# A change to a kernel

A Trainium2 kernel in Tile. Each change is traced through the code before it is run; then its result is given, and at the end why.

## The inputs

From the reference program:

~~~python
D_MODEL = 1024
BATCH = 1
SEQ = 256
DEPTH = 2
N_MIXERS = 4
HEAD_DIM = 64
N_HEADS = D_MODEL // HEAD_DIM
ROT_DIM = HEAD_DIM // 4
ROPE_THETA = 500000.0
Q_BLOCK = 128
DIL_CONFIGS = ((128, 1), (512, 4), (2048, 16))
N_HEADS_DIL = 8
DIL_GROUP_WIDTH = N_HEADS_DIL * HEAD_DIM
DIL_IN_WIDTH = len(DIL_CONFIGS) * 3 * DIL_GROUP_WIDTH
IDX_HEADS = 8
IDX_DIM = 64
TOPK_TOKENS = 256
DSA_IN_WIDTH = 3 * D_MODEL + IDX_HEADS * IDX_DIM + IDX_DIM + IDX_HEADS
MOBA_BLOCK = 256
MOBA_TOPK = 3
MOBA_Q_CHUNK = 32
D_FF = 4 * D_MODEL
PLE_DIM = 256
EPS = 1e-6
GRID_W = 64
CTX_LEN = 256
ROPE_THETA_2 = 10000.0
N_MOD = 6
MLA_HEADS = 8
MLA_NOPE = 64
MLA_ROPE = 32
MLA_V = 64
MLA_Q_RANK = 384
MLA_KV_RANK = 256
POOL_WINDOWS = (2, 4, 8, 16)
POOL_WIDTH = 512
POOL_GROUP = POOL_WIDTH // len(POOL_WINDOWS)
MIX0_IN = MLA_Q_RANK + MLA_KV_RANK + MLA_ROPE + POOL_WIDTH
MIX0_OUT = MLA_HEADS * MLA_V + POOL_WIDTH
GQA_HEADS = 8
GQA_KV_HEADS = 2
GQA_HEAD_DIM = 128
D_FF_2 = 2816
CONV_W = 3
def setup_inputs(seed=0):
    out = dict(first_inputs(seed))
    for name, value in second_inputs(seed + 1).items():
        if name != "x":
            out[name + "_2"] = value
    return out
def setup_inputs(seed=0):
    import zlib
    import numpy as np
    out = dict(_drawn_inputs(seed))
    spreads = {}
    factors = {'g_ple': 7.303,
     'ctx_2': 2.94,
     'b_mod_2': 2.848,
     'mla_g_q_2': 8.0,
     'mla_g_kv_2': 8.0,
     'pool_scale_2': 6.97,
     'gqa_g_q_2': 8.0,
     'gqa_g_k_2': 8.0,
     'ffn_conv_b_2': 8.0}
    for name, (base, spread) in spreads.items():
        noise = np.random.default_rng([zlib.crc32(name.encode()), seed]).standard_normal(out[name].shape)
        drawn = base * np.exp(spread * noise) if base else spread * noise
        out[name] = __import__('jax').numpy.asarray(drawn.astype(out[name].dtype))
    for name, factor in factors.items():
        out[name] = (out[name] * factor).astype(out[name].dtype)
    return out
~~~

## The kernel

This version passes the check below. Parts that the changes do not touch are left out, as marked.

~~~python
# ... lines 1 to 4 stand in the diff
from concourse import mybir
from concourse._compat import with_exitstack
F32 = mybir.dt.float32
F32R = mybir.dt.float32r
BF16 = mybir.dt.bfloat16
I32 = mybir.dt.int32
AF = mybir.ActivationFunctionType
ALU = mybir.AluOpType
AX = mybir.AxisListType
PSUM = bass.MemoryType.PSUM
DRAM = bass.MemoryType.DRAM
D = 1024
T = 256
KC = D // 128
FF1 = 4096
# ... lines 20 to 25 left out
FILL = dict(sb1=5.0, sb2=1.25, sb3=0.5, sb_end=6.0, sbd=6.0, sbm=0.8, m0=1.0, mix0=8.5, mix1=8.5, f1c=1.6,
            f1d=8.0, post0=9.6, post1=12.0, dp0=5.6, dp1=8.0, ple0=10.0, ple1=10.0, dl0=3.38, dl1=7.65, dl2=2.4,
            dl3=3.0, dl4=3.82, dl_end=4.0, dlm=1.0, dd=0.0, mp=1.05, ma=1.5, dm=10.2, f2=15.0, f2m=1.5, f2c=1.68,
            pre2=8.5, gq0=0.24, gq1=1.75)
DIL = ((128, 1), (512, 4), (2048, 16))
C_ID, C_NU, C_NO, C_SB, C_D0, C_D1 = 0, 128, 256, 384, 768, 1152
C_IF, C_A, C_C1, C_S1, C_ONE, C_END = 1920, 1928, 1992, 2248, 2376, 2380
def shape_constants():
    p = np.arange(128)
    c = np.zeros((128, C_END), np.float32)
    c[:, C_ID:C_ID + 128] = np.eye(128)
# ... lines 37 to 41 left out
    for g, (window, dil) in enumerate(DIL):
# ... lines 43 to 54 left out
    ca, sa = axial(32)
# ... lines 56 to 58 left out
    c[:, C_A:C_A + 32] = pack(ca)
# ... lines 60 to 66 left out
    for g, w in enumerate(POOL_WINDOWS):
# ... lines 68 to 73 left out
def pi_parts(m):
# ... lines 75 to 77 left out
    for _ in range(2):
# ... lines 79 to 81 left out
        parts.append(float(v))
        rest -= v
    parts.append(float(np.float32(rest)))
    return float(np.float32(1.0 / two_pi)), parts
@with_exitstack
def two_block_kernel(ctx: ExitStack, tc: tile.TileContext, a: dict, out: bass.AP, dbg=None):
    nc = tc.nc
    dbg = dbg or {}
    act, vec, gp, pe = nc.scalar, nc.vector, nc.gpsimd, nc.tensor
    const = ctx.enter_context(tc.tile_pool(name="const", bufs=1))
    wsp = ctx.enter_context(tc.tile_pool(name="wsp", bufs=4))
    whp = ctx.enter_context(tc.tile_pool(name="whp", bufs=4))
    mainp = ctx.enter_context(tc.tile_pool(name="mainp", bufs=8))
    tmpp = ctx.enter_context(tc.tile_pool(name="tmpp", bufs=2))
    rowp = ctx.enter_context(tc.tile_pool(name="rowp", bufs=2))
    smallp = ctx.enter_context(tc.tile_pool(name="smallp", bufs=8))
    fillp = ctx.enter_context(tc.tile_pool(name="fillp", bufs=1))
    dramp = ctx.enter_context(tc.tile_pool(name="dramp", bufs=1, space=DRAM))
    accp = ctx.enter_context(tc.tile_pool(name="accp", bufs=2, space=PSUM))
    mmp = ctx.enter_context(tc.tile_pool(name="mmp", bufs=2, space=PSUM))
    fxp = ctx.enter_context(tc.tile_pool(name="fxp", bufs=2, space=PSUM))
    def acc2():
        return accp.tile([128, 1024], F32, tag="acc", name="acc")
    def mm1():
        return mmp.tile([128, 512], F32, tag="mm", name="mm")
    def fx1():
        return fxp.tile([128, 512], F32, tag="fx", name="fx")
    def small(n=1):
        return smallp.tile([128, 16], F32, tag="s", name="s")[:, 0:n]
    def f32(x):
        return x.bitcast(F32)
    def save(name, t):
        if name in dbg:
            nc.sync.dma_start(out=dbg[name].rearrange("(t p) d -> p t d", p=128), in_=t)
    ident = const.tile([128, 128], F32, name="ident")
# ... lines 117 to 139 left out
        return wsp.tile([128, 1024], F32, tag="ws", name="ws")
    def wload(parts, n):
        st = stage()
        o = 0
        for src, shape in parts:
            w = int(np.prod(shape))
            dst = st[:, o:o + w]
            if len(shape) == 2:
                dst = dst.rearrange("p (x y) -> p x y", x=shape[0])
            nc.sync.dma_start(out=dst, in_=src)
            o += w
        h = whp.tile([128, 1024], F32R, tag="wh", name="wh")
        l = whp.tile([128, 1024], F32R, tag="wl", name="wl")
        for c in range(0, n, 512):
            s = slice(c, min(c + 512, n))
            act.copy(out=h[:, s], in_=st[:, s])
            vec.tensor_sub(out=l[:, s], in0=st[:, s], in1=f32(h[:, s]))
        return h[:, 0:n], l[:, 0:n]
    def rows_of(w, kc0, kn, c0, cn):
        return w[kc0 * 128:(kc0 + kn) * 128, c0:c0 + cn].rearrange("(k p) c -> p k c", p=128)
# ... lines 160 to 169 stand in the diff
    def row(src):
        t = rowp.tile([128, 1024], F32, tag="row", name="row")
        n = src.shape[-1]
        nc.sync.dma_start(out=t[:, 0:n], in_=src.partition_broadcast(128))
        return t[:, 0:n]
    def tmp(shape=(128, 1024)):
        n = int(np.prod(shape[1:]))
        return tmpp.tile([128, 1024], F32, tag="t4", name="t4")[:, 0:n]
    def rstd_of(ss, n, w):
        v = small(w)
        vec.tensor_scalar(out=v, in0=ss, scalar1=1.0 / n, scalar2=EPS, op0=ALU.mult, op1=ALU.add)
        r = small(w)
        gp.tensor_tensor(out=r, in0=v, in1=neghalf.to_broadcast([128, w]), op=ALU.pow)
        return r
    def rstd(src, n):
        j = tmpp.tile([128, 1024], BF16, tag="junk", name="junk", bufs=1)
        ss = small()
        act.activation(out=j[:, 0:n], in_=src, func=AF.Square, accum_out=ss)
        return rstd_of(ss, n, 1)
    def flip_group(src, grp, tt, bank):
        th, tl = grp
        cn = th.shape[1]
        ps = bank()
        for j in range(cn):
            pe.transpose(ps[:, j * 128:(j + 1) * 128], src[:, j * 128:(j + 1) * 128], ident)
        pv = ps[:, 0:cn * 128].rearrange("p (c t) -> p c t", c=cn)
        put_split(th[:, :, tt * 128:(tt + 1) * 128], tl[:, :, tt * 128:(tt + 1) * 128], pv)
    def to_T(src, f, tt, bank):
        c0 = 0
        for grp in f.groups:
# ... lines 200 to 221 stand in the diff
            per = 2 if paired else 4
            for c0 in range(0, n, per):
                cn = min(per, n - c0)
                if paired:
                    t = alloc([128, 2, cn, T], F32R, name)
                    th, tl = t[:, 0], t[:, 1]
                else:
                    th = alloc([128, cn, T], F32R, name + "h")
                    tl = alloc([128, cn, T], F32R, name + "l")
                self.groups.append((th, tl))
                for c in range(cn):
                    self.H.append(th[:, c, :])
                    self.L.append(tl[:, c, :])
        def put(self, c, src):
            put_split(self.H[c], self.L[c], src)
    def m4(shape, dt, name):
        return mainp.tile(shape, dt, tag="m4", name=name)
    def c4(shape, dt, name):
        return fillp.tile(shape, dt, tag="c4", name=name, bufs=11)
# ... lines 241 to 251 stand in the diff
        i = 0
        while i < n:
            m = 2 if i == n - 2 else 1
            kcs = order[i:i + m]
            tok_blocks(y, [(u.H[k], u.L[k]) for k in kcs], [wblock(w, k, 1, 0, 1024) for k in kcs],
                       i == 0, i + m == n)
            i += m
        return y
    queues = {"ctx": [], "mod": [], "main": []}
    credit = {"ctx": 0.0, "mod": 0.0, "main": 0.0}
    open_banks = {"ctx": False, "mod": False, "main": False}
    rival = {"ctx": "mod", "mod": "ctx"}
    ctx_ok = [True]
    dense = [0.0]
    def fill_step(q):
        try:
            w = next(queues[q][0])
            open_banks[q] = w < 0
            credit[q] -= abs(w)
        except StopIteration:
            open_banks[q] = False
            queues[q].pop(0)
            if q == "mod":
                credit[q] = 0.0
    def clean(q):
        while open_banks[q]:
            fill_step(q)
    def fill(n, q="ctx"):
        if q in rival:
            clean(rival[q])
        credit[q] += n
        while credit[q] > 0 and queues[q]:
            fill_step(q)
        if not queues[q]:
            credit[q] = 0.0
    def drain(g, q="ctx"):
        while g in queues[q]:
            fill(1 - credit[q], q)
    def drain_main():
        while queues["main"]:
            fill_step("main")
        credit["main"] = 0.0
    def until_dense(n):
        clean("mod")
# ... lines 296 to 301 stand in the diff
        elif ctx_ok[0]:
            fill(n)
# ... lines 304 to 312 stand in the diff
    gp.memset(sel[:, 0:1], 1.0)
    def setup_masks():
        st = stage()
        nc.sync.dma_start(out=st[:, 0:640], in_=ca[:, C_NU:C_NU + 640])
        vec.tensor_copy(out=ident_b, in_=ident)
        vec.tensor_copy(out=nu, in_=st[:, 0:128])
        vec.tensor_copy(out=no, in_=st[:, 128:256])
        vec.tensor_copy(out=sbm, in_=st[:, 256:640])
    def setup_cond():
        cr = tmp((128, 128))
        nc.sync.dma_start(out=cr[0:8, :], in_=a["c_2"].rearrange("b (k p) -> (b k) p", p=128))
        nc.sync.dma_start(out=cr[8:16, :], in_=a["c_ctx_2"].rearrange("(k p) -> k p", p=128))
        ps = fx1()
        pe.transpose(ps[:, 0:16], cr[0:16, :], ident[0:16, 0:16])
        gp.memset(cst, 0.0)
        act.activation(out=cst[:, :, 0:2], in_=ps[:, 0:16].rearrange("p (r k) -> p k r", r=2), func=AF.Silu)
    def setup_later():
        nc.sync.dma_start(out=misc, in_=ca[:, C_IF:C_END])
        pi = smallp.tile([128, 2], I32, name="posi")
        nc.sync.dma_start(out=pi, in_=a["positions"].rearrange("b (t p) -> p (b t)", p=128))
        pf = small(2)
        vec.tensor_copy(out=pf, in_=pi)
        ang = small(16)
        for tt in range(2):
            vec.tensor_scalar(out=ang[:, tt * 8:tt * 8 + 8], in0=misc_at(C_IF, 8), scalar1=pf[:, tt:tt + 1],
                              scalar2=None, op0=ALU.mult)
        magic = 12582912.0
        for m in (1024.0, 1.0):
            inv, parts = pi_parts(m)
            k = small(16)
            vec.tensor_scalar(out=k, in0=ang, scalar1=inv, scalar2=None, op0=ALU.mult)
            vec.tensor_scalar(out=k, in0=k, scalar1=magic, scalar2=None, op0=ALU.add)
            vec.tensor_scalar(out=k, in0=k, scalar1=-magic, scalar2=None, op0=ALU.add)
            for c in parts:
                nxt = small(16)
                vec.scalar_tensor_tensor(out=nxt, in0=k, scalar=-c, in1=ang, op0=ALU.mult, op1=ALU.add)
                ang = nxt
        lim = 3.1415925
        vec.tensor_scalar(out=ang, in0=ang, scalar1=lim, scalar2=-lim, op0=ALU.min, op1=ALU.max)
        ab = small(16)
# ... lines 353 to 355 left out
    def setup_last():
        st = stage()
        nc.sync.dma_start(out=st[:, 0:384], in_=ca[:, C_D0:C_D0 + 384])
        vec.tensor_copy(out=dm0, in_=st[:, 0:384])
        st = stage()
        nc.sync.dma_start(out=st[:, 0:768], in_=ca[:, C_D1:C_D1 + 768])
        vec.tensor_copy(out=dm1, in_=st[:, 0:768])
        for i in range(2):
# ... lines 364 to 366 left out
            ps = fx1()
            pe.transpose(ps[:, 0:88], cr[0:88, :], ident[0:88, 0:88])
# ... lines 369 to 371 left out
        ps = fx1()
        pe.transpose(ps[:, 0:4], cr[0:4, :], ident[0:4, 0:4])
        vec.tensor_copy(out=pscale, in_=ps[:, 0:4])
    mod = [dramp.tile([2, 6 * D], F32, name=f"mod{i}") for i in range(2)]
    mod_done = set()
    def mod_row(i, r, m):
        assert (i, m // 2) in mod_done
        return row(mod[i][r, m * D:(m + 1) * D])
    def gemv_gen(i, grps):
        w = a["w_mod_2"][i]
        for grp in grps:
            bt = fillp.tile([128, 512], F32, tag="xd", name="gvb", bufs=2)
            gp.memset(bt, 0.0)
            src = a["b_mod_2"][i, grp * 2048:(grp + 1) * 2048].rearrange("(q n) -> q n", q=4)
            for q in range(4):
                nc.sync.dma_start(out=bt[32 * q:32 * q + 2, :], in_=src[q, :].partition_broadcast(2))
            ps = fx1()
            for kc in range(8):
                for hf in range(2):
                    st = stage()
                    c0 = grp * 2048 + hf * 1024
                    nc.sync.dma_start(out=st, in_=w[kc * 128:(kc + 1) * 128, c0:c0 + 1024])
# ... lines 394 to 399 left out
            vec.scalar_tensor_tensor(out=mt, in0=ps, scalar=one_t[:, grp:grp + 1], in1=bt, op0=ALU.add, op1=ALU.add)
            for q in range(4):
                c0 = grp * 2048 + q * 512
                nc.sync.dma_start(out=mod[i][:, c0:c0 + 512], in_=mt[32 * q:32 * q + 2, :])
            mod_done.add((i, grp))
            yield 0.1
    def gemv_vec(p, tag, bufs, i, grp, nr):
        w = a["w_mod_2"][i]
        for half in range(nr):
            c0 = grp * 2048 + half * 1024
            accs = [p.tile([128, 2, 512], F32, tag=tag, name="ga", bufs=bufs) for _ in range(2)]
            for kc in range(8):
                for hf in range(3 - nr):
                    st = stage()
                    c1 = c0 + hf * 1024
                    nc.sync.dma_start(out=st, in_=w[kc * 128:(kc + 1) * 128, c1:c1 + 1024])
                    for r in range(nr):
                        o = accs[hf + r].rearrange("p q n -> p (q n)")
                        c = cst[:, kc, r:r + 1]
                        if kc == 0:
                            vec.tensor_scalar(out=o, in0=st, scalar1=c, scalar2=None, op0=ALU.mult)
                        else:
                            vec.scalar_tensor_tensor(out=o, in0=st, scalar=c, in1=o, op0=ALU.mult, op1=ALU.add)
                    yield
            clean("ctx")
            one = one_t[:, grp:grp + 1] if nr == 1 else float(2 * grp + half in (1, 4))
            bt = fillp.tile([128, 512], F32, tag="xd", name="gvb", bufs=2)
            gp.memset(bt, 0.0)
            ps = fx1()
            mt = tmp((128, 512))
            for q in range(4):
                c1 = c0 + (q if nr == 1 else q % 2) * 512
# ... lines 432 to 434 left out
            vec.scalar_tensor_tensor(out=mt, in0=ps, scalar=one, in1=bt, op0=ALU.add, op1=ALU.add)
            for q in range(4):
                c1 = c0 + (q if nr == 1 else q % 2) * 512
                r = 0 if nr == 1 else q // 2
                nc.sync.dma_start(out=mod[i][r:r + 1, c1:c1 + 512], in_=mt[32 * q:32 * q + 1, :])
            yield
        mod_done.add((i, grp))
    def post_norm(y, g, tt):
        r = rstd(y, D)
        t = tmp()
        vec.tensor_mul(out=t, in0=y, in1=g)
        vec.scalar_tensor_tensor(out=h[:, tt, :], in0=t, scalar=r, in1=h[:, tt, :], op0=ALU.mult, op1=ALU.add)
    def gated_add(y, g, tt):
        t = tmp()
        vec.tensor_mul(out=t, in0=y, in1=g)
        vec.tensor_add(out=h[:, tt, :], in0=h[:, tt, :], in1=t)
    def stick(u):
        w_in, w_out = a["w_in_sb"][0], a["w_out_sb"][0]
        with tc.tile_pool(name="sb", bufs=2) as p:
            o = Feat(m4, 8, "o", paired=True)
            qkv = {}
            def proj(g):
# ... lines 457 to 459 left out
                for part, dst in ((0, qT), (1, kT)):
                    blocks = [wblock(w_in, b * 4, 4, part * D + g * 256, 256) for b in range(2)]
                    ps = mm1()
                    for c in range(2):
                        for kc in range(8):
                            bh, bl = blocks[kc // 4]
                            s = slice(c * 128, (c + 1) * 128)
                            mm3(ps[:, c * 256:(c + 1) * 256], bh[:, kc % 4, s], bl[:, kc % 4, s],
# ... lines 468 to 476 left out
                blocks = [wblock(w_in, b * 4, 4, 2 * D + g * 256, 256) for b in range(2)]
                ps = mm1()
                for tt in range(2):
                    for kc in range(8):
                        bh, bl = blocks[kc // 4]
                        s = slice(tt * 128, (tt + 1) * 128)
                        mm3(ps[:, tt * 256:(tt + 1) * 256], u.H[kc][:, s], u.L[kc][:, s],
                            bh[:, kc % 4, :], bl[:, kc % 4, :], kc == 0, kc == 7)
# ... lines 485 to 489 left out
            def attend(g):
                qT, kT, v = qkv.pop(g)
                zs, parts = [], []
                for j in range(2):
                    z = acc2().rearrange("p (h n) -> p h n", h=2)
                    zs.append(z)
                    for hh in range(2):
                        pe.matmul(z[:, hh, 0:384], ident_b, sbm, start=True, stop=False)
                    for hh in range(2):
                        s = slice(64 * hh, 64 * hh + 64)
                        pe.matmul(z[:, hh, 0:256], kT[s, j, 0:128], qT[s, j, :], start=False, stop=False)
                    for hh in range(2):
                        s = slice(64 * hh, 64 * hh + 64)
# ... lines 503 to 505 left out
                    first = act.activation(out=e, in_=zv, func=AF.Abs)
                    if g == 0 and j == 0:
                        with tc.issue_after(first.ins if hasattr(first, "ins") else first):
# ... lines 509 to 511 left out
                    vec.scalar_tensor_tensor(out=e, in0=zv, scalar=0.0, in1=e, op0=ALU.max, op1=ALU.add)
# ... lines 513 to 515 left out
                    parts.append((sh, sl))
                    if j == 0:
                        yield FILL["sb3"]
                yield FILL["sb1"]
                for j in range(2):
                    z = zs[j]
                    sh, sl = parts[j]
                    for hh in range(2):
                        for x in (sh, sl):
                            pe.matmul(z[:, hh, 128:256], no, x[:, hh, 256:384], start=False, stop=False,
                                      skip_group_check=True)
                            pe.matmul(z[:, hh, 0:384], nu, x[:, hh, :], start=False, stop=x is sl,
# ... lines 528 to 530 left out
                    yield FILL["sb2"]
                    ps = mm1()
# ... lines 533 to 539 left out
                    yield FILL["sb3"]
# ... lines 541 to 545 left out
            fill(FILL["m0"], "mod")
            for g in range(4):
                if g < 3:
                    queues["main"].append(proj(g + 1))
                for t in attend(g):
                    work(t)
                    if g < 3:
                        fill(FILL["sbm"], "mod")
                drain_main()
                if g == 2:
                    drain(g_mod0a, "mod")
                    until_dense(FILL["sbd"])
            drain(g_mod0a, "mod")
            clean("ctx")
            setup_last()
            until_dense(FILL["sb_end"])
            y = lin_tok(o, 8, w_out)
        return y
    def ffn1(i, u, before_end):
        w1, w2 = a["w_ff_in"][i], a["w_ff_out"][i]
        G = FF1 // 256
        with tc.tile_pool(name="ff", bufs=2) as p:
            y = [acc2(), acc2()]
            hT = {}
            def up(g):
                blocks = [wblock(w1, b * 4, 4, g * 256, 256) for b in range(2)]
                ps = mm1()
                for c in range(2):
                    for kc in range(8):
                        bh, bl = blocks[kc // 4]
                        s = slice(c * 128, (c + 1) * 128)
                        mm3(ps[:, c * 256:(c + 1) * 256], bh[:, kc % 4, s], bl[:, kc % 4, s],
# ... lines 578 to 585 left out
            def down(g):
                hh, hl = hT.pop(g)
                us = [(hh[:, c, :], hl[:, c, :]) for c in range(2)]
                if g == G - 1:
                    tok_blocks(y, us, [wblock(w2, 2 * g + c, 1, 0, 1024) for c in range(2)], False, True)
                else:
                    for c in range(2):
                        tok_blocks(y, us[c:c + 1], [wblock(w2, 2 * g + c, 1, 0, 1024)], g == 0 and c == 0, False)
            def gemvs():
                for args in (((0, 2, 2),) if i == 0 else ((1, 1, 1), (1, 2, 1))):
                    yield from gemv_vec(p, "ga", 2, *args)
            gv = gemvs()
            up(0)
            for g in range(G):
                if g + 1 < G:
                    up(g + 1)
                next(gv, None)
                if i == 1:
                    pass
                elif g < G - 3:
                    fill(FILL["f1c"])
                elif g == G - 3:
                    until_dense(FILL["f1d"])
                if g == G - 2:
                    clean("ctx")
                    for _ in gv:
                        pass
                    before_end()
                down(g)
                if i == 1:
                    next(gv, None)
# ... lines 617 to 627 stand in the diff
            t = p.tile([128, 256], F32, tag="pin", name="pin", bufs=2)
            nc.sync.dma_start(out=t, in_=a["p"][i, 0, tt * 128:(tt + 1) * 128, :])
            to_T(t, pf, tt, mm1)
        return pf
    def ple_mm(i, p, pf):
        pw = p.tile([128, 2, D], F32, name="pw")
        for nh in range(2):
            bh, bl = wblock(a["w_ple"][i], 0, 2, nh * 512, 512)
            for tt in range(2):
                ps = mm1()
                for kc in range(2):
                    ts = slice(tt * 128, (tt + 1) * 128)
                    mm3(ps, pf.H[kc][:, ts], pf.L[kc][:, ts], bh[:, kc, :], bl[:, kc, :], kc == 0, kc == 1)
                act.copy(out=pw[:, tt, nh * 512:(nh + 1) * 512], in_=ps)
        return pw
    def softmax(ps, P, scale, hold=None):
        nm = small()
        vec.tensor_reduce(out=nm, in_=ps, axis=AX.X, op=ALU.max, negate=True)
        nb = small()
        vec.tensor_scalar(out=nb, in0=nm, scalar1=scale, scalar2=None, op0=ALU.mult)
        s = small()
        act.activation(out=P, in_=ps, func=AF.Exp, scale=scale, bias=nb, accum_out=s)
        r = small()
        vec.reciprocal(out=r, in_=s)
        vec.tensor_scalar(out=P, in0=P, scalar1=r, scalar2=None, op0=ALU.mult)
    def dilated(u):
        w_in, w_out = a["w_in_dil"][0], a["w_out_dil"][0]
        wv = w_in.rearrange("k (g r n) -> k g r n", g=3, r=3)
        with tc.tile_pool(name="dl", bufs=2) as p:
            o = Feat(m4, 4, "o", paired=True)
            keep = {}
            def proj(qr):
                v = p.tile([128, 2, 3, 128], F32, tag="v", name="v")
                qk = p.tile([128, 3, 512], F32, tag="qk", name="qk")
                for g in range(3):
                    ps = [mm1(), mm1()]
                    for kb in range(4):
                        parts = [(wv[(2 * kb + k) * 128:(2 * kb + k + 1) * 128, g, :, qr * 128:(qr + 1) * 128],
                                  (3, 128)) for k in range(2)]
                        bh, bl = wload(parts, 768)
                        for k in range(2):
                            kc = 2 * kb + k
                            for tt in range(2):
                                ts = slice(tt * 128, (tt + 1) * 128)
                                mm3(ps[tt][:, 0:384], u.H[kc][:, ts], u.L[kc][:, ts],
                                    bh[:, k * 384:(k + 1) * 384], bl[:, k * 384:(k + 1) * 384], kc == 0, kc == 7)
# ... lines 674 to 682 left out
                    vec.tensor_tensor(out=r[0], in0=x2, in1=s, op=ALU.mult)
                    vec.tensor_tensor(out=r[1], in0=x1, in1=s, op=ALU.mult)
                    vec.tensor_tensor(out=x1, in0=x1, in1=c, op=ALU.mult)
                    vec.tensor_tensor(out=x2, in0=x2, in1=c, op=ALU.mult)
                    vec.tensor_tensor(out=x1, in0=x1, in1=r[0], op=ALU.subtract)
                    vec.tensor_tensor(out=x2, in0=x2, in1=r[1], op=ALU.add)
                    ps = mm1()
                    for part in range(2):
                        for tt in range(2):
                            c0 = part * 256 + tt * 128
                            pe.transpose(ps[:, c0:c0 + 128],
                                         tok[:, tt, 2 * part:2 * part + 2, :].rearrange("p n d -> p (n d)"), ident)
# ... lines 695 to 697 left out
            def attend(qr, bank):
# ... lines 699 to 704 left out
                for g in range(3):
                    for hh in range(2):
                        s = slice(64 * hh, 64 * hh + 64)
# ... lines 708 to 710 left out
                for hh in range(2):
                    P = p.tile([128, 768], F32, tag="P", name="P")
                    softmax(sc[:, hh, 0:384], P[:, 0:384], 0.125)
                    Ps.append(P)
                yield FILL["dl0"]
                for hh in range(2):
                    ps = bank()
                    for g in range(3):
                        pe.transpose(ps[:, g * 128:(g + 1) * 128], Ps[hh][:, g * 128:(g + 1) * 128], ident)
# ... lines 720 to 724 left out
                for g in range(3):
                    for hh in range(2):
                        s = slice(64 * hh, 64 * hh + 64)
# ... lines 728 to 730 left out
                for hh in range(2):
                    P = p.tile([128, 768], F32, tag="P", name="P")
                    softmax(scs[hh][:, 0:768], P, 0.125)
                    Ps.append(P)
                yield FILL["dl1"]
                for hh in range(2):
                    ps = bank()
                    for g in range(3):
                        pe.transpose(ps[:, g * 128:(g + 1) * 128], Ps[hh][:, g * 256:g * 256 + 128], ident)
                    vec.tensor_copy(out=PT0[hh][:, :, 128:256], in_=ps[:, 0:384].rearrange("p (g t) -> p g t", g=3))
                    ps = bank()
                    for g in range(3):
                        pe.transpose(ps[:, g * 128:(g + 1) * 128], Ps[hh][:, g * 256 + 128:g * 256 + 256], ident)
                    act.copy(out=PT1[:, hh], in_=ps[:, 0:384].rearrange("p (g t) -> p g t", g=3))
                    yield FILL["dl2"]
                ps = bank()
# ... lines 747 to 756 left out
                yield FILL["dl3"]
            for _ in proj(0):
                pass
            clean("ctx")
            gv = gemv_vec(fillp, "c4", 11, 1, 0, 2)
            for qr in range(4):
                if qr < 3:
                    queues["main"].append(proj(qr + 1))
                ctx_ok[0] = qr == 3 and not queues["mod"]
                for t in attend(qr, fx1 if qr < 3 else mm1):
# ... lines 767 to 773 left out
            until_dense(FILL["dd"])
            fill(FILL["dl_end"])
# ... lines 776 to 781 left out
    def mm_pair():
        return [mm1(), mm1()]
    def fx_pair():
        return [fx1(), fx1()]
    def fx_half():
        t = fx1()
        return [t[:, 0:256], t[:, 256:512]]
    def lin_part(u, kn, w, c0, cn, pair):
        if pair is fx_pair:
            dense[0] = 6 * kn * cn / 2400.0
# ... lines 792 to 794 left out
        for k0 in range(0, kn, per):
            n = min(per, kn - k0)
            bh, bl = wblock(w, k0, n, c0, cn)
            for k in range(n):
                kc = k0 + k
                for tt in range(2):
                    ts = slice(tt * 128, (tt + 1) * 128)
                    mm3(ps[tt][:, 0:cn], u.H[kc][:, ts], u.L[kc][:, ts], bh[:, k, :], bl[:, k, :],
# ... lines 803 to 813 left out
        vec.tensor_tensor(out=t[0], in0=x1, in1=sb_, op=ALU.mult)
        vec.tensor_tensor(out=t[1], in0=x0, in1=sb_, op=ALU.mult)
        vec.tensor_tensor(out=x0, in0=x0, in1=cb, op=ALU.mult)
        vec.tensor_tensor(out=x1, in0=x1, in1=cb, op=ALU.mult)
        vec.tensor_tensor(out=x0, in0=x0, in1=t[0], op=ALU.subtract)
        vec.tensor_tensor(out=x1, in0=x1, in1=t[1], op=ALU.add)
    def mla_gen(u, rope, p, alloc, bank, pair, score_pair, res, prev):
# ... lines 821 to 828 left out
        for tt in range(2):
# ... lines 830 to 837 left out
        for tt in range(2):
# ... lines 839 to 848 left out
        for tt in range(2):
# ... lines 850 to 876 left out
        bh, bl = wblock(mla_w["mla_w_uk"], 0, 2, 0, 512)
# ... lines 878 to 883 left out
        for hf in range(2):
            kv = kT[hf].rearrange("p (c two) t -> p c two t", two=2)
            for e in range(2):
                src = ps[hf][64 * e:64 * e + 64, 0:512].rearrange("p (c t) -> p c t", c=2)
# ... lines 888 to 893 left out
        for tt in range(2):
            pe.transpose(ps1[0:32, tt * 128:(tt + 1) * 128], kr[:, tt, :], ident)
        krb = ps1[0:32, 0:256].unsqueeze(1).to_broadcast([32, 4, T])
        vec.tensor_copy(out=kT[0][64:96], in_=krb)
# ... lines 898 to 901 left out
        for tt in range(2):
# ... lines 903 to 1000 left out
        vec.scalar_tensor_tensor(out=t[:, 1:T], in0=g[:, 0:T - 1], scalar=cw[:, f:f + 1], in1=t[:, 1:T],
                                 op0=ALU.mult, op1=ALU.add)
        vec.scalar_tensor_tensor(out=t[:, 0:T - 1], in0=g[:, 1:T], scalar=cw[:, 2 * NCH + f:2 * NCH + f + 1],
                                 in1=t[:, 0:T - 1], op0=ALU.mult, op1=ALU.add)
        act.activation(out=t, in_=t, func=AF.Silu)
        vec.tensor_mul(out=t, in0=u, in1=t)
        put_split(hh, hl, t)
    def up_chunk(i, f, u, bank):
        w = a["ffn_w_up_2"][i].rearrange("k (r n) -> k r n", r=2)
        ps = bank()
        blocks = []
# ... lines 1012 to 1015 left out
        for r in range(2):
            for kc in range(8):
                bh, bl = blocks[kc // 4]
# ... lines 1019 to 1022 left out
    def ffn2(i, u):
        w2 = a["ffn_w_down_2"][i]
        with tc.tile_pool(name="f2", bufs=2) as p:
            y = [acc2(), acc2()]
            hT = {}
            def up(f):
                ps = up_chunk(i, f, u, mm1)
                hh = p.tile([128, T], F32R, tag="hh", name="hh", bufs=3)
                hl = p.tile([128, T], F32R, tag="hl", name="hl", bufs=3)
                conv_chunk(i, f, ps, p, hh, hl)
                hT[f] = (hh, hl)
            def down(fs):
                tok_blocks(y, [hT.pop(f) for f in fs], [wblock(w2, f, 1, 0, 1024) for f in fs],
                           fs[0] == 0, fs[-1] == NCH - 1)
            up(0)
            for f in range(NCH):
                if f + 1 < NCH:
                    up(f + 1)
                if i == 0 and f < NCH - 3:
                    credit["ctx"] += FILL["f2c"]
                    while credit["ctx"] > 0 and not ctx1_ready():
                        fill_step("ctx")
                elif i == 0 and f == NCH - 3:
                    while not ctx1_ready():
                        fill_step("ctx")
                    credit["ctx"] = 0.0
                if f < NCH - 3:
                    down([f])
            down([NCH - 3])
            down([NCH - 2, NCH - 1])
        return y
# ... lines 1054 to 1063 left out
        for tt in range(2):
# ... lines 1065 to 1068 left out
    def ctx_gen():
# ... lines 1070 to 1072 left out
        yield from mla_gen(u, False, fillp, c4, fx1, fx_pair, fx_half, res, None)
# ... lines 1074 to 1076 left out
        gate = c4([128, D], F32, "gate")
        nc.sync.dma_start(out=gate, in_=mod[0][1, 2 * D:3 * D].partition_broadcast(128))
        for nh in range(2):
            ps = yield from lin_part(cat, 8, mla_w["mix0_w_out"], nh * 512, 512, fx_pair)
            for tt in range(2):
                sl = slice(nh * 512, nh * 512 + 512)
# ... lines 1083 to 1085 left out
                vec.tensor_mul(out=t2, in0=ps[tt], in1=gate[:, sl])
# ... lines 1087 to 1090 left out
        f = [c4([128, D], F32, "fsum") for _ in range(2)]
        w2 = a["ffn_w_down_2"][0]
        groups = [(0, 4), (4, 4), (8, 4), (12, 4), (16, 4), (20, 2)]
        for gi, (f0, fn) in enumerate(groups):
            dense[0] = 20.0 if gi + 1 < len(groups) else 5.0
            yield 0.0
            hT = Feat(c4, 4, "hc")
            for k in range(fn):
                ps = up_chunk(0, f0 + k, u, fx1)
# ... lines 1100 to 1102 left out
            for nh in range(2):
                ps = [fx1(), fx1()]
                for k0 in range(0, fn, 2):
                    bh, bl = wblock(w2, f0 + k0, 2, nh * 512, 512)
                    for k in range(2):
                        for tt in range(2):
                            ts = slice(tt * 128, (tt + 1) * 128)
                            mm3(ps[tt], hT.H[k0 + k][:, ts], hT.L[k0 + k][:, ts], bh[:, k, :], bl[:, k, :],
                                k0 + k == 0, k0 + k == fn - 1)
                    yield -2.6
                for tt in range(2):
                    o = f[tt][:, nh * 512:(nh + 1) * 512]
# ... lines 1115 to 1119 left out
        dense[0] = 0.0
        gate = mod_row(0, 1, 5)
        for tt in range(2):
            t = c4([128, D], F32, "xc")
            nc.sync.dma_start(out=t, in_=xc_d[0][tt * 128:(tt + 1) * 128, :])
            vec.tensor_mul(out=f[tt], in0=f[tt], in1=gate)
            vec.tensor_add(out=t, in0=t, in1=f[tt])
            nc.sync.dma_start(out=xc_d[1][tt * 128:(tt + 1) * 128, :], in_=t)
    def gain_row(p, src):
        t = p.tile([128, 128], F32, tag="gr", name="gr", bufs=1)
        nc.sync.dma_start(out=t, in_=src.partition_broadcast(128))
        return t
    def gain_tables(p, grow):
# ... lines 1133 to 1135 left out
        for tt in range(2):
            vec.tensor_tensor(out=ct[:, tt].rearrange("p n two -> p (n two)"), in0=cc_t[:, tt, :], in1=grow, op=ALU.mult)
            vec.scalar_tensor_tensor(out=sn[:, tt, :, 0], in0=sc_t[:, tt, :], scalar=-1.0, in1=gv[:, :, 1],
                                     op0=ALU.mult, op1=ALU.mult)
            vec.tensor_tensor(out=sn[:, tt, :, 1], in0=sc_t[:, tt, :], in1=gv[:, :, 0], op=ALU.mult)
        return ct, sn
    def head_rstd(ps, nh, r):
        ss = small(nh)
        j = tmpp.tile([128, 1024], BF16, tag="junk", name="junk", bufs=1)
        for hd in range(nh):
            act.activation(out=j[:, hd * 128:(hd + 1) * 128], in_=ps[:, hd * 128:(hd + 1) * 128], func=AF.Square,
                           accum_out=ss[:, hd:hd + 1])
        return rstd_of(ss, 128, nh)
    def gain_rope(x, ps, nh, tt, tables):
        ct, sn = tables
        pv = ps.rearrange("p (h n two) -> p h n two", h=nh, two=2)
        A = tmp((128, nh * 128)).rearrange("p (h n two) -> p h n two", h=nh, two=2)
        for e in range(2):
            vec.tensor_tensor(out=A[:, :, :, e], in0=pv[:, :, :, 1 - e],
                              in1=sn[:, tt, :, e].unsqueeze(1).to_broadcast([128, nh, 64]), op=ALU.mult)
        flat = ct[:, tt].rearrange("p n two -> p (n two)").unsqueeze(1).to_broadcast([128, nh, 128])
        vec.tensor_tensor(out=x, in0=ps.rearrange("p (h d) -> p h d", h=nh), in1=flat, op=ALU.mult)
        vec.tensor_tensor(out=x, in0=x, in1=A.rearrange("p h n two -> p h (n two)"), op=ALU.add)
    def gqa_kv_gen(u, rope, p, al, bank, pair, res):
# ... lines 1160 to 1164 left out
        ps = yield from lin_part(u, KC, a["gqa_w_in_2"][0], 1024, 512, pair)
        for tt in range(2):
# ... lines 1167 to 1170 left out
            else:
                vec.tensor_tensor(out=kt[:, tt], in0=ps[tt][:, 0:256].rearrange("p (h d) -> p h d", h=2),
                                  in1=grow.unsqueeze(1).to_broadcast([128, 2, 128]), op=ALU.mult)
            vec.tensor_tensor(out=kt[:, tt], in0=kt[:, tt], in1=r.unsqueeze(2).to_broadcast([128, 2, 128]),
                              op=ALU.mult)
        yield 0.01
        ps1 = bank()
        for hh in range(2):
            for tt in range(2):
                o = hh * 256 + tt * 128
                pe.transpose(ps1[:, o:o + 128], kt[:, tt, hh, :], ident)
        vec.tensor_copy(out=kT.rearrange("p h t -> p (h t)"), in_=ps1)
# ... lines 1183 to 1185 left out
    def ctx1_gen():
# ... lines 1187 to 1189 left out
        yield from gqa_kv_gen(u, False, fillp, c4, fx1, fx_pair, gctx)
    def gqa(u):
        w_in, w_out = a["gqa_w_in_2"][0], a["gqa_w_out_2"][0]
        with tc.tile_pool(name="gq", bufs=2) as p:
            o = Feat(m4, 8, "o", paired=True)
            lat = {}
            def al(shape, dt, name):
                return p.tile(shape, dt, tag="qt" if name == "gkt" else name, name=name, bufs=2 if name == "PT" else 1)
            qTs, rqs = {}, {}
            q_tables = gain_tables(p, gain_row(p, a["gqa_g_q_2"][0]))
            def proj(hf, pair, bank):
# ... lines 1201 to 1203 left out
                ps = yield from lin_part(u, KC, w_in, hf * 512, 512, pair)
                for tt in range(2):
                    r = head_rstd(ps[tt], 4, None)
                    vec.tensor_scalar(out=rq[:, tt, :], in0=r, scalar1=float(128 ** -0.5), scalar2=None, op0=ALU.mult)
                    gain_rope(qt_[:, tt], ps[tt], 4, tt, q_tables)
                yield 0.01
                for tt in range(2):
                    ps1 = bank()
                    for hh in range(4):
                        pe.transpose(ps1[:, hh * 128:(hh + 1) * 128], qt_[:, tt, hh, :], ident)
# ... lines 1214 to 1217 left out
            g0 = proj(0, acc_pair, mm1)
            kvg = gqa_kv_gen(u, True, p, al, mm1, acc_pair, lat)
            queues["main"].extend([g0, kvg])
            while lat.get("kT") is None:
                fill_step("main")
            drain_main()
            keys = (gctx, lat)
            def attend(hf, score_pair):
                qT, rq = qTs[hf], rqs[hf]
                return soft_heads(
                    4, 2, lambda hd, qt: qT[:, hd, qt * 128:(qt + 1) * 128], lambda hd, n: keys[n]["kT"][:, hf, :],
                    lambda hd, n, kt: keys[n]["v"][:, kt, hf * 128:(hf + 1) * 128], 128,
                    lambda hd, qt: rq[:, qt, hd:hd + 1], (o, hf * 4), p, lambda s, n: al(s, F32, n), mm1, score_pair)
            queues["main"].append(proj(1, fx_pair, fx1))
            fill(FILL["gq1"], "main")
            for w in attend(0, acc_pair):
                work(FILL["gq0"] * w)
            drain_main()
            y = [acc2(), acc2()]
            def out_gen():
                for k in range(4):
                    tok_blocks(y, [(o.H[k], o.L[k])], [wblock(w_out, k, 1, 0, 1024)], k == 0, False)
                    yield 2.6
            queues["main"].append(out_gen())
# ... lines 1242 to 1287 stand in the diff
        res = {}
        def lat_alloc(shape, dt, name):
            if name in ("qT", "kT", "cat"):
                return m4(shape, dt, name)
            return p.tile(shape, dt, tag="l4", name=name, bufs=7)
        for w in mla_gen(u, True, p, lat_alloc, mm1, acc_pair, acc_pair, res, ctxk):
            fill(FILL["ma"] * abs(w) if "v" in res else FILL["mp"] * abs(w))
# ... lines 1295 to 1321 stand in the diff
        "mla_w_uv_2", "pool_w_2", "pool_scale_2", "mix0_w_out_2", "gqa_w_in_2", "gqa_g_q_2", "gqa_g_k_2",
        "gqa_w_out_2", "ffn_w_up_2", "ffn_conv_w_2", "ffn_conv_b_2", "ffn_w_down_2", "g_final_2"]
def build(inputs, dbg_names=()):
    import concourse.bacc as bacc
    nc = bacc.Bacc("TRN2", target_bir_lowering=False, num_devices=1)
    arrays, aps = {}, {}
    items = {n: np.ascontiguousarray(inputs[n]) for n in _INS}
    items.update(shape_constants())
    for name, v in items.items():
        arrays[f"in_{name}"] = v
        aps[name] = nc.dram_tensor(f"in_{name}", v.shape, mybir.dt.from_np(v.dtype), kind="ExternalInput").ap()
    out = nc.dram_tensor("out_0", (1, T, D), F32, kind="ExternalOutput").ap()
    dbg = {n: nc.dram_tensor("dbg_" + n, (T, D), F32, kind="ExternalOutput").ap() for n in dbg_names}
    with tile.TileContext(nc) as tc:
        two_block_kernel(tc, aps, out, dbg)
    return nc, arrays
def kernel(**inputs):
    from concourse.bass_utils import run_bass_kernel_spmd
# ... lines 1340 to 1342 left out
~~~

## The check

Each version is built for the chip and then run in the instruction-level simulator with its race detector on. The run must end, and the outputs must be finite and agree with the reference within bounds. A version can fail by a data race, a semaphore race, a deadlock, NaN or inf, wrong values, a read of memory that it has not written, or a refusal by the build. The simulator fills memory that was never written with NaN and refuses most reads of bytes that still belong to an earlier tile. Tile gives a tile its slot at its first write; tiles of one tag take their slots in the order in which the code first writes them, while other ready work may be reordered; a deadlock over slots is found when the kernel is built.

## Change 1, to the kernel above

~~~diff
--- before.py
+++ after.py
@@ -1,4 +1,4 @@
-from contextlib import ExitStack
+from contextlib import ExitStack, nullcontext
 import numpy as np
 import concourse.bass as bass
 import concourse.tile as tile
@@ -160,10 +160,11 @@
     def wblock(w, kc0, kn, c0, cn):
         h, l = wload([(rows_of(w, kc0, kn, c0, cn), (kn, cn))], kn * cn)
         return (h.rearrange("p (k c) -> p k c", k=kn), l.rearrange("p (k c) -> p k c", k=kn))
+    last_mm = [None]
     def mm3(o, lh, ll, rh, rl, start, stop):
         pe.matmul(o, lh, rh, start=start, stop=False)
         pe.matmul(o, lh, rl, start=False, stop=False)
-        pe.matmul(o, ll, rh, start=False, stop=stop)
+        last_mm[0] = pe.matmul(o, ll, rh, start=False, stop=stop)
     def put_split(h, l, src):
         act.copy(out=h, in_=src)
         vec.tensor_sub(out=l, in0=src, in1=f32(h))
@@ -200,22 +201,20 @@
             w = grp[0].shape[1] * 128
             flip_group(src[:, c0:c0 + w], grp, tt, bank)
             c0 += w
-    def norm_one(src, g, shift, f, tt, bank):
+    def norm_vec(src, g, shift):
         u = tmp()
         if shift is not None:
             vec.tensor_mul(out=u, in0=src, in1=g)
         r = rstd(src, D)
-        c0 = 0
-        for grp in f.groups:
-            w = grp[0].shape[1] * 128
-            s = slice(c0, c0 + w)
+        for s in (slice(0, 512), slice(512, 1024)):
             if shift is None:
                 vec.scalar_tensor_tensor(out=u[:, s], in0=src[:, s], scalar=r, in1=g[:, s], op0=ALU.mult, op1=ALU.mult)
             else:
                 vec.scalar_tensor_tensor(out=u[:, s], in0=u[:, s], scalar=r, in1=shift[:, s],
                                          op0=ALU.mult, op1=ALU.add)
-            flip_group(u[:, s], grp, tt, bank)
-            c0 += w
+        return u
+    def norm_one(src, g, shift, f, tt, bank):
+        to_T(norm_vec(src, g, shift), f, tt, bank)
     class Feat:
         def __init__(self, alloc, n, name, paired=False):
             self.H, self.L, self.groups = [], [], []
@@ -241,11 +240,14 @@
     def tok_blocks(y, us, blocks, first, last):
         for tt in range(2):
             ts = slice(tt * 128, (tt + 1) * 128)
-            for k, ((uh, ul), (bh, bl)) in enumerate(zip(us, blocks)):
-                for nh in range(2):
-                    s = slice(nh * 512, nh * 512 + 512)
-                    mm3(y[tt][:, s], uh[:, ts], ul[:, ts], bh[:, 0, s], bl[:, 0, s],
-                        first and k == 0, last and k == len(us) - 1)
+            steps = [(k, nh) for k in range(len(us)) for nh in range(2)]
+            if last:
+                steps.sort(key=lambda x: x[1])
+            for k, nh in steps:
+                (uh, ul), (bh, bl) = us[k], blocks[k]
+                s = slice(nh * 512, nh * 512 + 512)
+                mm3(y[tt][:, s], uh[:, ts], ul[:, ts], bh[:, 0, s], bl[:, 0, s],
+                    first and k == 0, last and k == len(us) - 1)
     def lin_tok(u, n, w, order=None, y=None):
         y = y or [acc2(), acc2()]
         order = order or list(range(n))
@@ -296,6 +298,15 @@
         while queues["ctx"] and dense[0] < n:
             fill_step("ctx")
         credit["ctx"] = 0.0
+    def fill_dense(n):
+        clean("mod")
+        last_mm[0] = None
+        while n > 0 and queues["ctx"] and dense[0] > 0.1:
+            before = credit["ctx"]
+            fill_step("ctx")
+            n -= before - credit["ctx"]
+        credit["ctx"] = min(credit["ctx"], 0.0)
+        return last_mm[0]
     def work(n):
         if queues["main"]:
             fill(n, "main")
@@ -304,9 +315,9 @@
     h = const.tile([128, 2, D], F32, name="h")
     ca = a["const_a"]
     nc.sync.dma_start(out=h[:, 0, :], in_=a["x"][0, 0:128, :])
+    nc.sync.dma_start(out=ident, in_=ca[:, C_ID:C_ID + 128])
+    g_first = row(a["g_mix_pre"][0])
     nc.sync.dma_start(out=h[:, 1, :], in_=a["x"][0, 128:256, :])
-    g_first = row(a["g_mix_pre"][0])
-    nc.sync.dma_start(out=ident, in_=ca[:, C_ID:C_ID + 128])
     gp.memset(neghalf, -0.5)
     gp.memset(halfpi, float(np.pi / 2))
     gp.memset(sel, 0.0)
@@ -617,11 +628,12 @@
         return y
     def ple(i, u, pw):
         y = lin_tok(u, KC, a["w_ple_gate"][i])
-        for tt in range(2):
+        def add(tt):
             t = tmp()
             act.activation(out=t, in_=y[tt], func=AF.Sigmoid)
             vec.tensor_mul(out=t, in0=t, in1=pw[:, tt, :])
             vec.tensor_add(out=h[:, tt, :], in0=h[:, tt, :], in1=t)
+        return add
     def ple_in(i, p):
         pf = Feat(lambda s, d, n: p.tile(s, d, name=n), 2, "pf")
         for tt in range(2):
@@ -1242,46 +1254,53 @@
             for w in attend(1, fx_pair):
                 work(FILL["gq0"] * w)
             drain_main()
-            for ks in ((4,), (5,), (6, 7)):
+            for ks in ((4,), (5, 6, 7)):
                 tok_blocks(y, [(o.H[k], o.L[k]) for k in ks], [wblock(w_out, k, 1, 0, 1024) for k in ks],
                            False, ks[-1] == 7)
         return y
-    def main_norm(g, shift=None):
+    def main_norm(g, shift=None, pre=None, n=(0.0, 0.0), banks=(mm1, mm1)):
         u = Feat(m4, KC, "u")
+        toks = []
         for tt in range(2):
-            norm_one(h[:, tt, :], g, shift, u, tt, mm1)
+            if pre:
+                pre(tt)
+            toks.append(norm_vec(h[:, tt, :], g, shift))
+        for tt in range(2):
+            ins = fill_dense(n[tt]) if n[tt] else None
+            with tc.issue_after(getattr(ins, "ins", ins)) if ins is not None else nullcontext():
+                to_T(toks[tt], u, tt, banks[tt])
         return u
     g_ctx, g_ctx1 = ctx_gen(), ctx1_gen()
     g_mod0a = gemv_gen(0, (0, 1))
     queues["mod"].append(g_mod0a)
     queues["ctx"].extend([g_ctx, g_ctx1])
-    u = main_norm(g_first)
+    u = main_norm(g_first, banks=(mm1, fx1))
+    def behind(y, g, f):
+        return lambda tt: f(y[tt], g, tt)
+    def filler(name, held=3.0):
+        return (FILL[name] - held, held)
+    def gated_norm(y, i, m, j, k, name):
+        with tc.tile_pool(name="rw", bufs=1) as p:
+            gate = p.tile([128, D], F32, name="gate")
+            nc.sync.dma_start(out=gate, in_=mod[i][0, m * D:(m + 1) * D].partition_broadcast(128))
+            return main_norm(mod_row(j, 0, k + 1), mod_row(j, 0, k), pre=behind(y, gate, gated_add), n=filler(name))
     for i in range(2):
         y = stick(u) if i == 0 else dilated(u)
-        g = row(a["g_mix_post"][i])
-        for tt in range(2):
-            post_norm(y[tt], g, tt)
+        u = main_norm(row(a["g_ffn_pre"][i]), pre=behind(y, row(a["g_mix_post"][i]), post_norm), n=filler(f"mix{i}"))
         save(f"h{i}a", h)
-        u = main_norm(row(a["g_ffn_pre"][i]))
-        fill(FILL[f"mix{i}"])
         with tc.tile_pool(name="pl", bufs=1) as p:
             pf = []
             y = ffn1(i, u, lambda: pf.append(ple_in(i, p)))
             pw = ple_mm(i, p, pf[0])
-            g = row(a["g_ffn_post"][i])
-            for tt in range(2):
-                post_norm(y[tt], g, tt)
+            u = main_norm(row(a["g_ple"][i]), pre=behind(y, row(a["g_ffn_post"][i]), post_norm), n=filler(f"post{i}"))
             save(f"h{i}b", h)
-            u = main_norm(row(a["g_ple"][i]))
-            fill(FILL[f"post{i}"])
             until_dense(FILL[f"dp{i}"])
-            ple(i, u, pw)
+            add = ple(i, u, pw)
+            if i == 0:
+                u = main_norm(row(a["g_mix_pre"][1]), pre=add, n=filler("ple0"))
+            else:
+                u = main_norm(mod_row(0, 0, 1), mod_row(0, 0, 0), pre=add, n=filler("ple1"))
         save(f"h{i}c", h)
-        if i == 0:
-            u = main_norm(row(a["g_mix_pre"][1]))
-            fill(FILL["ple0"])
-    u = main_norm(mod_row(0, 0, 1), mod_row(0, 0, 0))
-    fill(FILL["ple1"])
     while "kT" not in ctxk:
         fill(1)
     with tc.tile_pool(name="ml", bufs=1) as p:
@@ -1295,27 +1314,31 @@
         until_dense(FILL["dm"])
         y = lin_tok(res["cat"], 8, mla_w["mix0_w_out"])
     for i in range(2):
-        if i == 1:
-            u = main_norm(mod_row(1, 0, 1), mod_row(1, 0, 0))
-            fill(FILL["pre2"])
+        u = gated_norm(y, i, 2, i, 3, "f2")
+        save(f"xl{i}a", h)
+        y = ffn2(i, u)
+        if i == 0:
+            u = gated_norm(y, 0, 5, 1, 0, "pre2")
+            save("xl0b", h)
             y = gqa(u)
-        g = mod_row(i, 0, 2)
-        for tt in range(2):
-            gated_add(y[tt], g, tt)
-        save(f"xl{i}a", h)
-        u = main_norm(mod_row(i, 0, 4), mod_row(i, 0, 3))
-        fill(FILL["f2"])
-        y = ffn2(i, u)
-        g = mod_row(i, 0, 5)
-        for tt in range(2):
-            gated_add(y[tt], g, tt)
-        save(f"xl{i}b", h)
-    g = row(a["g_final_2"])
+    gate, g = mod_row(1, 0, 5), row(a["g_final_2"])
     for tt in range(2):
-        r = rstd(h[:, tt, :], D)
         t = tmp()
-        vec.scalar_tensor_tensor(out=t, in0=h[:, tt, :], scalar=r, in1=g, op0=ALU.mult, op1=ALU.mult)
-        nc.sync.dma_start(out=out[0, tt * 128:(tt + 1) * 128, :], in_=t)
+        j = tmpp.tile([128, 1024], BF16, tag="junk", name="junk", bufs=1)
+        ss = small(2)
+        for nh in range(2):
+            s = slice(nh * 512, nh * 512 + 512)
+            vec.tensor_mul(out=t[:, s], in0=y[tt][:, s], in1=gate[:, s])
+            vec.tensor_add(out=h[:, tt, s], in0=h[:, tt, s], in1=t[:, s])
+            act.activation(out=j[:, s], in_=h[:, tt, s], func=AF.Square, accum_out=ss[:, nh:nh + 1])
+        sq = small()
+        vec.tensor_add(out=sq, in0=ss[:, 0:1], in1=ss[:, 1:2])
+        r = rstd_of(sq, D, 1)
+        for nh in range(2):
+            s = slice(nh * 512, nh * 512 + 512)
+            vec.scalar_tensor_tensor(out=t[:, s], in0=h[:, tt, s], scalar=r, in1=g[:, s], op0=ALU.mult, op1=ALU.mult)
+            nc.sync.dma_start(out=out[0, tt * 128:(tt + 1) * 128, s], in_=t[:, s])
+    save("xl1b", h)
 _INS = ["x", "p", "positions", "w_in_sb", "w_out_sb", "w_in_dil", "w_out_dil", "g_mix_pre", "g_mix_post",
         "g_ffn_pre", "g_ffn_post", "w_ff_in", "w_ff_out", "g_ple", "w_ple_gate", "w_ple", "c_2", "ctx_2",
         "c_ctx_2", "w_mod_2", "b_mod_2", "mix0_w_in_2", "mla_g_q_2", "mla_w_uq_2", "mla_g_kv_2", "mla_w_uk_2",
~~~

### Trace

1. Hunks in order.
 - Import: adds `nullcontext`.
 - `mm3`: records its last matmul in `last_mm[0]`.
 - `norm_vec`: split out of `norm_one`; a `t4` tile now outlives the function.
 - `tok_blocks`: on `last`, steps are sorted by bank half `nh`.
 - `fill_dense`: new; runs ctx steps only while `dense[0] > 0.1`.
 - Start: the loads of `ident`, `g_first` and the second half of `h` change order.
 - `ple`: returns `add` instead of running it.
 - gqa: last blocks `(5, 6, 7)` taken together.
 - `main_norm`: `pre`, both norms, then a fill and `to_T` under `tc.issue_after`.
 - `gated_norm`: pool `rw`, one 4 KiB gate tile; `row` tag used twice.
 - Outer loops rearranged; the final norm works in halves.

2. Does the bank-sorted `tok_blocks` keep accumulation right? For `us` of two the order becomes (0,0),(1,0),(0,1),(1,1). Each half of `y[tt]` is 512 fp32, one 2 KiB bank. Within a bank k still rises; `first and k == 0` is the first write and `last and k == len(us) - 1` the last. No bank receives a second start. Values are unchanged.

3. Do three weight blocks fit in gqa? `whp` has four slots each for `wh` and `wl`, and each `wblock(w_out, k, 1, 0, 1024)` takes one slot of each. Three are held across both `tt`, plus at most the k=4 block being released: four. `ws` has four slots and each stage is freed by its copies. The set k = 0..3, 4, 5..7 is complete, and only k=7 carries `last`.

4. `t4` has two slots. Run `main_norm` with `pre=post_norm`: t0 takes slot A, u0 takes B, t1 takes A after t0's last read, u1 takes A after t1's last read. Both u0 and u1 then remain until their `to_T`. Two tiles fit, and no wait inside this sequence points forward.

5. What if a ctx step run by `fill_dense` calls `tmp()`? Its first write would wait for u0, whose transposes are queued behind `last_mm`. A cycle forms if that last matmul depends on the ctx tile. The loop enters only while `dense[0] > 0.1`. In `lin_part` the printed work is `wblock` and `mm3`, which use `ws`, `wh`, `wl` and `fx`, none of them `t4`.

6. In the ctx feed-forward part, `dense[0] = 20.0` covers `up_chunk` and the convolution. A third `up_chunk` would need an `fx` bank freed by the first convolution, so a `tmp()` there would close the cycle. `conv_chunk` receives a pool `p`, as in `conv_chunk(i, f, ps, p, hh, hl)`; the lines that make its `t` are left out. The printed lines give no `tmp()` in that span. This remains the riskiest place, not a finding.

7. `fill_dense` first does `clean("mod")`, and a gemv step may take `tmp()`. Is a mod bank ever open there? The visible mod queue holds only `g_mod0a`, and `drain(g_mod0a, "mod")` runs in `stick` before the first non-zero `n`. The first `main_norm` has n = (0.0, 0.0). So `clean` has nothing to run.

8. `fill_dense` accounting: for `pre2`, n is (5.5, 3.0). With 2.6 steps the first call runs three and the second up to two. `fill_step` subtracts the cost from `credit`, and `min(credit["ctx"], 0.0)` leaves a debt. Later `fill(n)` does less. Could something required stay undone? `while "kT" not in ctxk: fill(1)` keeps adding until done; `until_dense` runs without credit; `ffn2` loops on `ctx1_ready()`. What completes `gctx` before gqa's attention is in lines left out; no printed line makes it rest on the old `fill(FILL["pre2"])`.

9. Less ctx progress also helps the assert in `mod_row(0, 1, 5)`: (0, 2) is added by the gemvs of the first `ffn1`, and ctx reaches it no earlier than before.

10. `issue_after`: the first transpose of `to_T` is a PE instruction behind an earlier-traced PE matmul, an edge in program order. `getattr(ins, "ins", ins)` matches the form in `attend`. With no dense work `last_mm[0]` was set to None, so `nullcontext()` is used.

11. `row` has two slots. `row(g_ffn_pre)` is made first, then `row(g_mix_post)`; both stay live through the second `norm_vec`. `gated_norm` needs three rows, but its gate is in `rw`, so only shift and scale use `row`. Any ctx row comes after all reads of the two, so it waits on earlier work only.

12. `gated_norm` reads `mod[i][0, ...]` directly without the assert. Calls: (0, m=2), (0, m=5), (1, m=2), needing groups (0,1), (0,2), (1,1). These are written in `stick`, the first `ffn1` and the second `ffn1`; rows (1,0) come from the dilated block's gemv. All precede. Tile orders the DRAM read after the write.

13. The late order is mla output, gated_norm(0,2→3), ffn2(0), gated_norm(0,5→1,0), gqa, gated_norm(1,2→3), ffn2(1), gate 5. That is the old sequence. `add` runs inside pool `pl`, so `pw` is alive; y's `acc` banks are released after `pre(1)`. `rw` adds 4 KiB where `ml`, `f2` and `gq` are closed.

14. First norm: `banks=(mm1, fx1)` makes two groups, so two `fx` banks of two; n is zero, so no ctx bank is interleaved. The reordered loads write the same tiles before their reads.

15. Final part: per half, `tensor_mul` has one PSUM input, then h is updated and Square writes its own `ss` column. `sq` is the sum over both halves, and `rstd_of(sq, D, 1)` divides by 1024. t's half is overwritten after its add has read it; each half DMA covers 512 columns. Values agree with the full-row form up to rounding.

16. Weighing: arithmetic, pool slots and data sources hold. The riskiest new access is holding u0 and u1 in both `t4` slots over ctx steps; the guard `dense[0] > 0.1` limits these to matmul spans, with the convolution's scratch unseen. A slot deadlock is the main alternative. The forecast is a pass.

Verdict before the run: it passes the check (chance of passing: 75 in 100).

### Result

The version passed the check.

## Why change 1 passed

A near version deadlocked:

~~~text
DeadlockException: Deadlock detected!
Tile row_12242 (needed by I-12243, InstDMACopy from kernel.py::174) is waiting for a slot of tag 'row' (without tag= or offset=, a tile's tag is its name) of pool 'rowp' (bufs=2); all of that tag's slots are held by row_12238, row_12240.
Tile wh_12705 (needed by I-12707, InstTensorCopy from kernel.py::155) is waiting for a slot of tag 'wh' (without tag= or offset=, a tile's tag is its name) of pool 'whp' (bufs=4); all of that tag's slots are held by wh_12547, wh_12558, wh_12628, wh_12639.
[cut]
~~~

From that version to this one:

~~~diff
--- before.py
+++ after.py
@@ -1280,4 +1280,9 @@
     def filler(name, held=3.0):
         return (FILL[name] - held, held)
+    def gated_norm(y, i, m, j, k, name):
+        with tc.tile_pool(name="rw", bufs=1) as p:
+            gate = p.tile([128, D], F32, name="gate")
+            nc.sync.dma_start(out=gate, in_=mod[i][0, m * D:(m + 1) * D].partition_broadcast(128))
+            return main_norm(mod_row(j, 0, k + 1), mod_row(j, 0, k), pre=behind(y, gate, gated_add), n=filler(name))
     for i in range(2):
         y = stick(u) if i == 0 else dilated(u)
@@ -1310,10 +1315,9 @@
         y = lin_tok(res["cat"], 8, mla_w["mix0_w_out"])
     for i in range(2):
-        u = main_norm(mod_row(i, 0, 4), mod_row(i, 0, 3), pre=behind(y, mod_row(i, 0, 2), gated_add), n=filler("f2"))
+        u = gated_norm(y, i, 2, i, 3, "f2")
         save(f"xl{i}a", h)
         y = ffn2(i, u)
         if i == 0:
-            u = main_norm(mod_row(1, 0, 1), mod_row(1, 0, 0), pre=behind(y, mod_row(0, 0, 5), gated_add),
-                          n=filler("pre2"))
+            u = gated_norm(y, 0, 5, 1, 0, "pre2")
             save("xl0b", h)
             y = gqa(u)
~~~

The tightest place is the `row` tag of `rowp`, which has `bufs=2`. `main_norm` now uses the gate, the gain and the shift together: `pre(tt)` and `norm_vec` run for tt = 0 and then for tt = 1, so every row tile is still needed in the round for tt = 1: the gate in `pre(1)`, the gain and the shift in the second `norm_vec`. The lines that keep it right are in `gated_norm`: `gate = p.tile([128, D], F32, name="gate")` in pool `rw`, loaded straight from `mod[i][0, ...]`. Only `mod_row(j, 0, k + 1)` and `mod_row(j, 0, k)` then take `row` slots, two for two.

The near version passed `mod_row(i, 0, 4)`, `mod_row(i, 0, 3)` and `mod_row(i, 0, 2)` to one `main_norm`. Its message shows the third tile, row_12242, waiting while row_12238 and row_12240 hold both slots. Those two are released only after `norm_vec` for tt = 1, which follows `gated_add`, which needs the third row: a cycle. The wait on `wh` in the same message is likely a consequence, since weight loads pile up behind the blocked norm. The rule, that tiles of one tag share `bufs` slots, comes from the message and the code. The build stopped there, so nothing reached a chip.

The trace in hindsight. The forecast was right. Step 11 decided it: "`gated_norm` needs three rows, but its gate is in `rw`, so only shift and scale use `row`." Yet step 16 ranked the two `t4` slots as riskiest, and the near run shows `row` was the tight tag. Step 14's count of two `fx` banks is right, but the two groups come from `Feat(m4, KC, "u")`, four chunks to a group, and not from `banks`, which only gives `mm1` to tt = 0 and `fx1` to tt = 1. Step 11 is inexact where it says that both rows "stay live through the second `norm_vec`": `row(a["g_mix_post"][i])` is last read in `pre(1)`, just before it. The pass settles the build-time doubt over `t4` in steps 5 and 6, which rested on left-out lines of `conv_chunk`, and the `gctx` doubt in step 8.

To carry over. When a change merges consecutive uses of row tiles into one helper that interleaves them over both token halves, count the tiles of that tag live at once against `bufs`, including those created as call arguments.
